# A change to a kernel

A Trainium2 kernel in Tile for eight cores. Each change is traced through the code before it is run; then its result is given, and at the end why.

## The inputs

From the reference program:

~~~python
D_MODEL = 1024
BATCH = 1
SEQ = 1024
DEPTH = 1
ATTN_HEADS = 8
ATTN_HEAD_DIM = 64
ATTN_V_DIM = 2 * ATTN_HEAD_DIM
ATTN_WIDTH = ATTN_HEADS * 2 * ATTN_HEAD_DIM
Q_BLOCK = 128
CONV_WIDTH = 512
CONV_K = 3
POOL_WINDOWS = (2, 4, 8, 16)
POOL_GROUP = 128
POOL_WIDTH = POOL_GROUP * len(POOL_WINDOWS)
N_BRANCH = 3
D_FF = -(-8 * D_MODEL // (3 * 256)) * 256
EPS = 1e-6
OFF_Q = 0
OFF_K = OFF_Q + ATTN_WIDTH
OFF_V = OFF_K + ATTN_WIDTH
OFF_CB = OFF_V + ATTN_WIDTH
OFF_CC = OFF_CB + CONV_WIDTH
OFF_CH = OFF_CC + CONV_WIDTH
OFF_POOL = OFF_CH + CONV_WIDTH
OFF_GATE = OFF_POOL + POOL_WIDTH
IN_COLS = OFF_GATE + N_BRANCH * D_MODEL
kernel_name = "hybrid_diffattn_conv_pool_gated"
_drawn_inputs = setup_float32
def setup_float32(seed: int = 0) -> dict:
    key = jax.random.key(0)
    ks = jax.random.split(key, 24)
    f32 = jnp.float32
    nrm = lambda k, shape, fan_in: jax.random.normal(k, shape, f32) * fan_in ** -0.5
    gain = lambda k, shape: 1.0 + 0.02 * jax.random.normal(k, shape, f32)
    L, D = DEPTH, D_MODEL
    return {
        "x": jax.random.normal(ks[0], (BATCH, SEQ, D), f32),
        "g_pre_mix": gain(ks[1], (L, D)),
        "w_in": nrm(ks[2], (L, D, IN_COLS), D),
        "b_gate": 0.02 * jax.random.normal(ks[3], (L, N_BRANCH * D), f32),
        "lambda_q1": 0.1 * jax.random.normal(ks[4], (L, ATTN_HEAD_DIM), f32),
        "lambda_k1": 0.1 * jax.random.normal(ks[5], (L, ATTN_HEAD_DIM), f32),
        "lambda_q2": 0.1 * jax.random.normal(ks[6], (L, ATTN_HEAD_DIM), f32),
        "lambda_k2": 0.1 * jax.random.normal(ks[7], (L, ATTN_HEAD_DIM), f32),
        "subln_g": gain(ks[8], (L, ATTN_V_DIM)),
        "w_attn_proj": nrm(ks[9], (L, ATTN_WIDTH, D), ATTN_WIDTH),
        "conv_w": nrm(ks[10], (L, CONV_K, CONV_WIDTH), CONV_K),
        "w_conv_proj": nrm(ks[11], (L, CONV_WIDTH, D), CONV_WIDTH),
        "pool_w": nrm(ks[12], (L, len(POOL_WINDOWS), POOL_GROUP, POOL_GROUP), POOL_GROUP),
        "pool_scale": 1.0 + 0.1 * jax.random.normal(ks[13], (L, POOL_WIDTH), f32),
        "w_pool_proj": nrm(ks[14], (L, POOL_WIDTH, D), POOL_WIDTH),
        "w_out": nrm(ks[15], (L, D, D), D),
        "g_post_mix": gain(ks[16], (L, D)),
        "g_pre_ffn": gain(ks[17], (L, D)),
        "w_gate_up": nrm(ks[18], (L, D, 2 * D_FF), D),
        "w_down": nrm(ks[19], (L, D_FF, D), D_FF),
        "g_post_ffn": gain(ks[20], (L, D)),
    }
def setup_float32(seed=0):
    import zlib
    import numpy as np
    out = dict(_drawn_inputs(seed))
    spreads = {}
    factors = {'b_gate': 8.0,
     'lambda_k1': 4.161,
     'lambda_q2': 4.429,
     'subln_g': 6.254,
     'g_post_mix': 3.472,
     'g_pre_ffn': 3.462,
     'g_post_ffn': 18.538,
     'pool_scale': 2.692}
    for name, (base, spread) in spreads.items():
        noise = np.random.default_rng([zlib.crc32(name.encode()), seed]).standard_normal(out[name].shape)
        drawn = base * np.exp(spread * noise) if base else spread * noise
        out[name] = __import__('jax').numpy.asarray(drawn.astype(out[name].dtype))
    for name, factor in factors.items():
        out[name] = (out[name] * factor).astype(out[name].dtype)
    return out
def setup_inputs():
    return {k: jnp.asarray(v).astype(jnp.bfloat16) for k, v in setup_float32(0).items()}
~~~

## The kernel

This version passes the check below. Lines that stand in the diff are not repeated here, as marked.

~~~python
import numpy as np
from concourse import mybir
import concourse.bass as bass
BF = mybir.dt.bfloat16
F32 = mybir.dt.float32
AF = mybir.ActivationFunctionType
ALU = mybir.AluOpType
AX = mybir.AxisListType
ET = mybir.EngineType
G8 = [list(range(8))]
EPS = 1e-6
NEG = -30000.0
OFF_Q, OFF_K, OFF_V = 0, 1024, 2048
# ... lines 14 to 37 stand in the diff
    with (
        tc.sbuf_pool(name="big", bufs=1) as big,
        tc.sbuf_pool(name="mix", bufs=1) as mix,
        tc.sbuf_pool(name="con", bufs=1) as con,
        tc.sbuf_pool(name="tmp", bufs=2) as tmp,
        tc.psum_pool(name="ps", bufs=1) as psp,
    ):
        def bt(shape, dt, name, off):
            return big.tile(shape, dt, name=name, offset=off)
        def mt(shape, dt, name, off, **kw):
            return mix.tile(shape, dt, name=name, offset=off, **kw)
        def ps1(shape=(128, 512), dt=F32):
# ... lines 50 to 56 stand in the diff
        wcp = bt([128, 4, 1024], BF, "wcp", 64 * KB)
        wpp = bt([128, 4, 1024], BF, "wpp", 72 * KB)
        wo = bt([128, 8, 1024], BF, "wo", 80 * KB)
# ... lines 60 to 109 stand in the diff
        sync.dma_start(out=xown[:], in_=x_in[bass.ds(pid * 128, 128), :])
        for nm_, t_ in (("w_attn_proj", wap), ("w_out", wo)):
            for hf_ in range(2):
                sync.dma_start(out=t_[:, hf_ * 4:(hf_ + 1) * 4, :],
# ... lines 114 to 126 stand in the diff
            pool.tensor_tensor(out=dst, in0=dst, in1=mhalf[:], op=ALU.pow)
        cols = con.tile([128, 32], F32, name="cols")
# ... lines 129 to 135 stand in the diff
        gprec = con.tile([128, 8], F32, name="gprec")
        def small_g():
            p = ps1((128, 32), BF)
            pe.transpose(p[:, 0:8], rows[0:8, :], ident[0:8, 0:8])
            dve.tensor_copy(out=gprec[:], in_=p[:, 0:8])
        def small_rest():
            p = ps1((128, 32), BF)
# ... lines 143 to 155 stand in the diff
            dve.tensor_scalar(out=subs[:], in0=cols[:, R_SUB:R_SUB + 1], scalar1=0.8, scalar2=None, op0=ALU.mult)
# ... lines 157 to 182 stand in the diff
        def proj_T(col, h):
            p = ps1()
# ... lines 185 to 196 stand in the diff
                s = 4 * h + j
# ... lines 198 to 244 stand in the diff
        def S(i):
            W = (i + 1) * 128
            if i < 4:
                s = ps2()
                sc = [s[:, 0:W], s[:, 512:512 + W]]
            else:
                sc = [ps2()[:, 0:W] for _ in range(2)]
            for c in range(2):
                for n0 in range(0, W, 512):
                    n = min(512, W - n0)
                    pe.matmul(sc[c][:, n0:n0 + n], qT[c * 64:(c + 1) * 64, i * 128:W], kT[c * 64:(c + 1) * 64, n0:n0 + n],
                              start=True, stop=(n0 + n < W))
            for c in range(2):
                pe.matmul(sc[c][:, i * 128:W], ident[:], maskn[:], start=False, stop=True)
            nm = tmp.tile([128, 2], F32, name="nm")
            ll = tmp.tile([128, 2], F32, name="ll")
            if i < 4:
                dve.tensor_reduce(out=nm[:], in_=s[:].rearrange("p (c w) -> p c w", c=2)[:, :, 0:W], axis=AX.X, op=ALU.max, negate=True)
            Ps = []
            for c in range(2):
                if i >= 4:
                    dve.tensor_reduce(out=nm[:, c:c + 1], in_=sc[c], axis=AX.X, op=ALU.max, negate=True)
                P = big.tile([128, 1024], BF, name=f"P{c}", tag=f"P{c}", offset=(T + 6 + 4 * c) * KB, bufs=2)
                act.activation(out=P[:, :W], in_=sc[c], func=AF.Exp, bias=nm[:, c:c + 1], accum_out=ll[:, c:c + 1])
# ... lines 269 to 298 stand in the diff
                nb = min(4, i + 1 - j0)
                p = ps1()
                for jj in range(nb):
                    for c in range(2):
                        pe.matmul(p[:, jj * 128:(jj + 1) * 128], Ps[c][:, (j0 + jj) * 128:(j0 + jj + 1) * 128], D[:, c, :],
                                  start=(c == 0), stop=(c == 1))
                d = PTt[:, j0:j0 + nb, :].rearrange("p a b -> p (a b)")
                if j0:
                    act.copy(out=d, in_=p[:, :nb * 128])
                else:
                    dve.tensor_copy(out=d, in_=p[:, :nb * 128])
        def PV(i):
            PTt = st_[i]
            o = ps1((128, 128))
            for j in range(i + 1):
                pe.matmul(o[:], PTt[:, j, :], V[:, j, :], start=(j == 0), stop=(j == i))
            oj = tmp.tile([128, 128], F32, name="oj")
            os_ = tmp.tile([128, 1], F32, name="os")
            orr = tmp.tile([128, 1], F32, name="orr")
            act.activation(out=oj[:], in_=o[:], func=AF.Square, accum_out=os_[:])
            rstd_of(orr[:], os_[:], 128)
            y = tmp.tile([128, 128], BF, name="y")
            dve.tensor_scalar(out=y[:], in0=o[:], scalar1=orr[:], scalar2=float(np.sqrt(128.0)), op0=ALU.mult, op1=ALU.mult)
            st_[i] = y
        def Y(i):
# ... lines 324 to 360 stand in the diff
        gus = guf + gul
        wd = [bt([128, 4, 1024], BF, f"wd{k}", (48 + 8 * k) * KB) for k in (2, 3, 0, 1)]
        wd.append(bt([128, 4, 1024], BF, "wd4", 80 * KB))
        wd.append(bt([128, 2, 1024], BF, "wd5", 88 * KB))
# ... lines 365 to 449 stand in the diff
                pgu = []
                for u in range(2):
                    p = ps1()
                    for j in range(nb):
                        for k in range(8):
                            pe.matmul(p[:, j * 128:(j + 1) * 128], gus[b][:, k, u, j * 128:(j + 1) * 128], hT[:, k, :],
                                      start=(k == 0), stop=(k == 7))
                    pgu.append(p)
                n = nb * 128
                t = tmp.tile([128, 512], F32, name="ft", tag="f32s", bufs=2)
                act.activation(out=t[:, :n], in_=pgu[0][:, :n], func=AF.Tanh, scale=0.5)
                t2 = tmp.tile([128, 512], F32, name="ft2", tag="f32s", bufs=2)
# ... lines 462 to 478 stand in the diff
            for n in range(2):
                s = slice(n * 512, (n + 1) * 512)
                dve.scalar_tensor_tensor(out=ob[:, s], in0=fg[:, s], scalar=st[:, 15:16], in1=xm[:, s], op0=ALU.mult, op1=ALU.add)
                inc = cc.remote_dma_broadcast_einops(oall[n][:], ob[:, s], remote_sem=cc.sems[n], repeat="R p c -> S p R c")
                cc.wait_inc(cc.sems[n], inc, acquire=[oall[n][:]])
        for n in range(2):
            sync.dma_start(out=out[0].rearrange("(r p) c -> p r c", p=128)[:, :, n * 512:(n + 1) * 512], in_=oall[n][:])
~~~

## The check

Each version is built for the chip and then run in the instruction-level simulator with its race detector on. The run must end, and the outputs must be finite and agree with the reference within bounds. A version can fail by a data race, a semaphore race, a deadlock, NaN or inf, wrong values, a read of memory that it has not written, or a refusal by the build. The simulator fills memory that was never written with NaN and refuses most reads of bytes that still belong to an earlier tile. Tile gives a tile its slot at its first write; tiles of one tag take their slots in the order in which the code first writes them, while other ready work may be reordered; a deadlock over slots is found when the kernel is built.

## Change 1, to the kernel above

~~~diff
--- before.py
+++ after.py
@@ -14,24 +14,31 @@
 OFF_CB, OFF_CC, OFF_CH, OFF_POOL, OFF_GATE = 3072, 3584, 4096, 4608, 5120
 DFF = 2816
 KB = 1024
+PIECES = ((0, 512), (512, 256), (768, 256))
 def input_shard_spec():
     return {}
-def _pool_table():
-    t = np.zeros((8, 64, 20), np.float32)
+def _bands():
+    bf = mybir.dt.np(BF)
+    t = np.zeros((8, 128, 8, 128), np.float64)
+    a = np.arange(128)
+    dist = a[None, :] - a[:, None]
     for r in range(8):
         w = 2 ** (r // 2 + 1)
-        t[r, :, 0] = float(w >= 4)
-        t[r, :, 1] = float(w >= 8)
-        t[r, :, 2] = float(w >= 16)
-        t[r, :, 3] = 1.0 / w
-        for j in range(16):
-            t[r, :, 4 + j] = w / min(j + 1, w)
-    return t
+        t[r, :, 0] = dist == 1
+        t[r, :, 1] = dist == 2
+        t[r, :, 2] = dist + 128 == 1
+        t[r, :, 3] = dist + 128 == 2
+        t[r, :, 4] = ((dist >= 0) & (dist < w)) / w - (dist == 0)
+        t[r, :, 5] = (dist + 128 < w) / w
+        first = ((dist >= 0) & (dist < w)) / np.minimum(a + 1, w)[None, :] - (dist == 0)
+        t[r, :, 6] = first.astype(bf).astype(np.float64)
+        t[r, :, 7] = first - t[r, :, 6]
+    return t.astype(bf)
 def kernel(tc, ins, outs):
     nc = tc.nc
     out = outs[0]
     sync, act, dve, pool, pe = nc.sync, nc.scalar, nc.vector, nc.gpsimd, nc.tensor
-    ptab = nc.inline_tensor(_pool_table(), name="pool_table")
+    btab = nc.inline_tensor(_bands(), name="band_table")
     w_in = ins["w_in"][0]
     x_in = ins["x"][0]
     pid = sync.partition_id()
@@ -50,7 +57,8 @@
             return psp.tile(list(shape), dt, name="b1", tag="b1", bufs=4)
         def ps2():
             return psp.tile([128, 1024], F32, name="b2", tag="b2", bufs=2)
-        xs = bt([128, 8, 1024], BF, "xs", 0)
+        xsh = [bt([128, 4, 1024], BF, f"xs{h}", 8 * h * KB) for h in range(2)]
+        xs = lambda i: xsh[i // 4][:, i % 4, :]
         xT = bt([128, 8, 1024], BF, "xT", 16 * KB)
         wi = bt([128, 8, 1024], BF, "wi", 32 * KB)
         wap = bt([128, 8, 1024], BF, "wap", 48 * KB)
@@ -60,50 +68,57 @@
         guf = [bt([128, 8, 2, 512], BF, f"gu{b}", (96 + 16 * b) * KB) for b in range(3)]
         T = 144
         def ld_x(i):
-            sync.dma_start(out=xs[:, i, :], in_=x_in[i * 128:(i + 1) * 128, :])
+            sync.dma_start(out=xs(i), in_=x_in[i * 128:(i + 1) * 128, :])
         def ld_w(dst0, n, src0, mul):
             sync.dma_start(
                 out=wi[:, :, dst0:dst0 + n],
                 in_=w_in[:, bass.ds(pid * mul + src0, n)].rearrange("(k p) n -> p k n", p=128),
             )
         rows = con.tile([32, 128], BF, name="rows")
-        R_GPRE, R_GFFN, R_PSC, R_BG, R_SUB, R_CW, R_LAM = 0, 8, 16, 20, 23, 24, 27
+        R_GPRE, R_GFFN, R_PSC, R_BG, R_SUB, R_LAM = 0, 8, 16, 20, 23, 24
         pool.memset(rows[:], 0.0)
         ident = con.tile([128, 128], BF, name="ident")
         maskn = con.tile([128, 128], BF, name="maskn")
         pool.memset(ident[:], 0.0)
         pool.affine_select(out=ident[:], in_=ident[:], compare_op=ALU.not_equal, fill=1.0,
                            base=0, pattern=[[-1, 128]], channel_multiplier=1)
+        ones = con.tile([128, 128], F32, name="ones")
+        pool.memset(ones[:], 1.0)
         mhalf = con.tile([128, 1], F32, name="mhalf")
         pool.memset(mhalf[:], -0.5)
-        ld_x(0)
-        ld_x(1)
-        sync.dma_start(out=rows[R_GPRE:R_GPRE + 8, :], in_=ins["g_pre_mix"][0].rearrange("(c p) -> c p", p=128))
-        ld_x(2)
-        ld_x(3)
+        def row(r, src, n=1, w=128):
+            sync.dma_start(out=rows[r:r + n, 0:w], in_=src)
+        vec = lambda nm: ins[nm][0].rearrange("(c p) -> c p", p=128)
+        row(R_GPRE, vec("g_pre_mix"), 8)
+        for i in range(4):
+            ld_x(i)
         ld_w(0, 128, OFF_Q, 128)
+        row(R_SUB, ins["subln_g"][0:1, :])
         ld_w(128, 128, OFF_K, 128)
+        row(R_LAM, ins["lambda_q1"][0:1, :], 1, 64)
         ld_w(256, 128, OFF_V, 128)
-        sync.dma_start(out=rows[R_PSC:R_PSC + 4, :], in_=ins["pool_scale"][0].rearrange("(c p) -> c p", p=128))
-        sync.dma_start(out=rows[R_BG:R_BG + 3, :], in_=ins["b_gate"][0][bass.ds(pid * 384, 384)].rearrange("(c p) -> c p", p=128))
-        sync.dma_start(out=rows[R_GFFN:R_GFFN + 8, :], in_=ins["g_pre_ffn"][0].rearrange("(c p) -> c p", p=128))
-        sync.dma_start(out=rows[R_SUB:R_SUB + 1, :], in_=ins["subln_g"][0:1, :])
-        sync.dma_start(out=rows[R_CW:R_CW + 3, 0:64], in_=ins["conv_w"][0][:, bass.ds(pid * 64, 64)])
-        for j, n in enumerate(("lambda_q1", "lambda_k1", "lambda_q2", "lambda_k2")):
-            sync.dma_start(out=rows[R_LAM + j:R_LAM + j + 1, 0:64], in_=ins[n][0:1, :])
-        for i in range(4, 8):
+        row(R_LAM + 1, ins["lambda_k1"][0:1, :], 1, 64)
+        ld_w(384, 64, OFF_CB, 64)
+        row(R_LAM + 2, ins["lambda_q2"][0:1, :], 1, 64)
+        ld_w(448, 64, OFF_POOL, 64)
+        row(R_LAM + 3, ins["lambda_k2"][0:1, :], 1, 64)
+        ld_w(512, 64, OFF_CC, 64)
+        row(R_PSC, vec("pool_scale"), 4)
+        ld_w(576, 64, OFF_CH, 64)
+        row(R_BG, ins["b_gate"][0][bass.ds(pid * 384, 384)].rearrange("(c p) -> c p", p=128), 3)
+        ld_x(4)
+        row(R_GFFN, vec("g_pre_ffn"), 8)
+        for i in range(5, 8):
             ld_x(i)
-        ld_w(384, 64, OFF_CB, 64)
-        ld_w(448, 64, OFF_POOL, 64)
-        ld_w(512, 64, OFF_CC, 64)
-        ld_w(576, 64, OFF_CH, 64)
         ld_w(640, 384, OFF_GATE, 384)
-        ptb = con.tile([128, 20], F32, name="ptb")
-        sync.dma_start(out=ptb[64:128, :], in_=ptab[bass.ds(pid, 1), :, :].rearrange("o c n -> (o c) n"))
+        cwb = con.tile([128, 3, 64], BF, name="cwb")
+        sync.dma_start(out=cwb[:], in_=ins["conv_w"][0:1, :, bass.ds(pid * 64, 64)].to_broadcast([128, 3, 64]))
+        bands = mt([128, 8, 128], BF, "bands", 23 * KB)
+        sync.dma_start(out=bands[:], in_=btab[bass.ds(pid, 1), :, :, :].rearrange("o p a b -> (o p) a b"))
         xown = con.tile([128, 1024], BF, name="xown")
         gpm = con.tile([128, 1024], BF, name="gpm")
         gpf = con.tile([128, 1024], BF, name="gpf")
-        poolw = con.tile([128, 4, 128], BF, name="poolw")
+        poolw = mt([128, 4, 128], BF, "poolw", 25 * KB)
         sync.dma_start(out=poolw[:], in_=ins["pool_w"][0].rearrange("g c d -> c g d"))
         sync.dma_start(out=wcp[:], in_=ins["w_conv_proj"][0].rearrange("(k p) n -> p k n", p=128))
         sync.dma_start(out=wpp[:], in_=ins["w_pool_proj"][0].rearrange("(k p) n -> p k n", p=128))
@@ -114,13 +129,15 @@
                                in_=ins[nm_][0][hf_ * 512:(hf_ + 1) * 512, :].rearrange("(k p) n -> p k n", p=128))
         sync.dma_start(out=gpm[:], in_=ins["g_post_mix"][0:1, :].to_broadcast([128, 1024]))
         sync.dma_start(out=gpf[:], in_=ins["g_post_ffn"][0:1, :].to_broadcast([128, 1024]))
+        for t in (gpm, gpf):
+            pool.tensor_scalar(out=t[:], in0=t[:], scalar1=32.0, scalar2=None, op0=ALU.mult)
         wgu = ins["w_gate_up"][0]
         def ld_gu(t, b):
             n = min(512, DFF - b * 512)
             for u in range(2):
                 sync.dma_start(out=t[:, :, u, :n],
                                in_=wgu[:, u * DFF + b * 512:u * DFF + b * 512 + n].rearrange("(k p) n -> p k n", p=128))
-        for b in range(3):
+        for b in range(2):
             ld_gu(guf[b], b)
         def rstd_of(dst, ss, n):
             pool.tensor_scalar(out=dst, in0=ss, scalar1=n * EPS, scalar2=None, op0=ALU.add)
@@ -129,7 +146,6 @@
         gpre = cols[:, R_GPRE:R_GPRE + 8]
         gffn = cols[:, R_GFFN:R_GFFN + 8]
         psc = cols[:, R_PSC:R_PSC + 4]
-        cw = cols[0:64, R_CW:R_CW + 3]
         bgh = con.tile([128, 3], F32, name="bgh")
         subs = con.tile([128, 1], F32, name="subs")
         nlam = con.tile([128, 1], F32, name="nlam")
@@ -143,13 +159,11 @@
             pe.transpose(p[:], rows[:], ident[0:32, 0:32])
             dve.tensor_copy(out=cols[:], in_=p[:])
             lp = con.tile([64, 2], F32, name="lp")
-            ones = con.tile([64, 128], F32, name="ones")
-            pool.memset(ones[:], 1.0)
             for j in range(2):
                 pool.tensor_tensor(out=lp[:, j:j + 1], in0=cols[0:64, R_LAM + 2 * j:R_LAM + 2 * j + 1],
                                    in1=cols[0:64, R_LAM + 2 * j + 1:R_LAM + 2 * j + 2], op=ALU.mult)
             p = ps1((128, 2))
-            pe.matmul(p[:], ones[:], lp[:], start=True, stop=True)
+            pe.matmul(p[:], ones[0:64, :], lp[:], start=True, stop=True)
             lexp = con.tile([128, 2], F32, name="lexp")
             act.activation(out=lexp[:], in_=p[:], func=AF.Exp)
             dve.scalar_tensor_tensor(out=nlam[:], in0=lexp[:, 1:2], scalar=-0.2, in1=lexp[:, 0:1], op0=ALU.add, op1=ALU.subtract)
@@ -157,26 +171,55 @@
             dve.tensor_scalar(out=bgh[:], in0=cols[:, R_BG:R_BG + 3], scalar1=0.5, scalar2=None, op0=ALU.mult)
         xss = con.tile([128, 8], F32, name="xss")
         xr = con.tile([128, 8], F32, name="xr")
-        def xnorm(h):
-            for i in range(4 * h, 4 * h + 4):
-                junk = tmp.tile([128, 1024], BF, name="junk")
-                if i % 2 == 0:
-                    act.activation(out=junk[:], in_=xs[:, i, :], func=AF.Square, accum_out=xss[:, i:i + 1])
-                else:
-                    dve.scalar_tensor_tensor(out=junk[:], in0=xs[:, i, :], scalar=1.0, in1=xs[:, i, :],
-                                             op0=ALU.mult, op1=ALU.mult, accum_out=xss[:, i:i + 1])
-                rstd_of(xr[:, i:i + 1], xss[:, i:i + 1], 1024)
-                dve.tensor_scalar(out=xs[:, i, :], in0=xs[:, i, :], scalar1=xr[:, i:i + 1], scalar2=32.0, op0=ALU.mult, op1=ALU.mult)
-        def xtrans(h):
+        Rb = bt([128, 512], F32, "Rb", 4 * KB)
+        dg = bt([128, 4, 128], F32, "dg", 6 * KB)
+        def fold(lo, n, mul=1.0):
+            for k in range(8):
+                d = wi[:, k, lo:lo + n]
+                dve.tensor_scalar(out=d, in0=d, scalar1=gprec[:, k:k + 1], scalar2=mul, op0=ALU.mult, op1=ALU.mult)
+        def sq(i, eng):
+            junk = tmp.tile([128, 1024], BF, name="junk")
+            if eng is act:
+                act.activation(out=junk[:], in_=xs(i), func=AF.Square, accum_out=xss[:, i:i + 1])
+            else:
+                dve.scalar_tensor_tensor(out=junk[:], in0=xs(i), scalar=1.0, in1=xs(i),
+                                         op0=ALU.mult, op1=ALU.mult, accum_out=xss[:, i:i + 1])
+        def rs4(h):
+            s = slice(4 * h, 4 * h + 4)
+            pool.tensor_scalar(out=xr[:, s], in0=xss[:, s], scalar1=1024 * EPS, scalar2=None, op0=ALU.add)
+            pool.tensor_tensor(out=xr[:, s], in0=xr[:, s], in1=mhalf[:].to_broadcast([128, 4]), op=ALU.pow)
+        def xfirst():
+            for i in range(4):
+                pt = ps1((128, 1024), BF)
+                for c in range(8):
+                    pe.transpose(pt[:, c * 128:(c + 1) * 128], xsh[0][:, i, c * 128:(c + 1) * 128], ident[:])
+                sq(i, act)
+                dve.tensor_copy(out=xT[:, :, i * 128:(i + 1) * 128], in_=pt[:].rearrange("p (a b) -> p a b", a=8))
+            rs4(0)
+            pool.tensor_scalar(out=xr[:, 0:4], in0=xr[:, 0:4], scalar1=32.0, scalar2=None, op0=ALU.mult)
+        def rmm():
+            for i in range(4):
+                dve.tensor_scalar(out=dg[:, i, :], in0=ident[:], scalar1=xr[:, i:i + 1], scalar2=None, op0=ALU.mult)
+            p = ps1()
+            for i in range(4):
+                pe.matmul(p[:, i * 128:(i + 1) * 128], ones[:], dg[:, i, :], start=True, stop=True)
+            act.copy(out=Rb[:], in_=p[:])
+        def xnorm1():
+            for i in range(4, 8):
+                sq(i, act if i % 2 else dve)
+            rs4(1)
+            for i in range(4, 8):
+                dve.tensor_scalar(out=xs(i), in0=xs(i), scalar1=xr[:, i:i + 1], scalar2=32.0, op0=ALU.mult, op1=ALU.mult)
+        def xtrans1():
             for c in range(8):
                 pt = ps1((128, 512), BF)
                 for j in range(4):
-                    pe.transpose(pt[:, j * 128:(j + 1) * 128], xs[:, 4 * h + j, c * 128:(c + 1) * 128], ident[:])
-                d = xT[:, c, h * 512:(h + 1) * 512]
+                    pe.transpose(pt[:, j * 128:(j + 1) * 128], xsh[1][:, j, c * 128:(c + 1) * 128], ident[:])
+                d = xT[:, c, 512:1024]
                 if c % 2:
-                    dve.tensor_scalar(out=d, in0=pt[:], scalar1=gprec[:, c:c + 1], scalar2=None, op0=ALU.mult)
+                    dve.tensor_copy(out=d, in_=pt[:])
                 else:
-                    act.activation(out=d, in_=pt[:], func=AF.Copy, scale=gprec[:, c:c + 1])
+                    act.copy(out=d, in_=pt[:])
         qT = bt([128, 1024], BF, "qT", (T + 0) * KB)
         kT = bt([128, 1024], BF, "kT", (T + 2) * KB)
         V = bt([128, 8, 128], BF, "V", (T + 4) * KB)
@@ -185,12 +228,15 @@
             for k in range(8):
                 pe.matmul(p[:], wi[:, k, col:col + 128], xT[:, k, h * 512:(h + 1) * 512], start=(k == 0), stop=(k == 7))
             return p
-        def q_(h):
-            p = proj_T(0, h)
-            act.activation(out=qT[:, h * 512:(h + 1) * 512], in_=p[:], func=AF.Copy, scale=0.125)
-        def k_(h):
-            p = proj_T(128, h)
-            dve.tensor_copy(out=kT[:, h * 512:(h + 1) * 512], in_=p[:])
+        def qk(h, col, dst):
+            p = proj_T(col, h)
+            d = dst[:, h * 512:(h + 1) * 512]
+            if h == 0:
+                return lambda: dve.tensor_tensor(out=d, in0=p[:], in1=Rb[:], op=ALU.mult)
+            if col:
+                dve.tensor_copy(out=d, in_=p[:])
+            else:
+                act.copy(out=d, in_=p[:])
         def v_(h):
             p = ps1()
             for j in range(4):
@@ -198,47 +244,68 @@
                 for k in range(8):
                     pe.matmul(p[:, j * 128:(j + 1) * 128], xT[:, k, s * 128:(s + 1) * 128], wi[:, k, 256:384],
                               start=(k == 0), stop=(k == 7))
-            act.copy(out=V[:, 4 * h:4 * h + 4, :], in_=p[:].rearrange("p (a b) -> p a b", a=4))
-        cA = bt([128, 1040], F32, "cA", 0)
-        cB = bt([128, 1040], F32, "cB", 4160)
-        cC = bt([128, 1040], F32, "cC", 8320)
-        cps = bt([128, 8, 128], BF, "cps", 12480)
-        U = lambda t, sh: t[64:128, 16 - sh:1040 - sh]
-        L = lambda t, sh=0: t[0:64, 16 - sh:1040 - sh]
-        def cp_a(h):
-            p = proj_T(384, h)
-            act.copy(out=cA[:, 16 + h * 512:16 + (h + 1) * 512], in_=p[:])
-        def cp_b(h):
-            sl = slice(16 + h * 512, 16 + (h + 1) * 512)
-            p = proj_T(512, h)
-            act.copy(out=cB[0:64, sl], in_=p[64:128, :])
-            dve.tensor_tensor(out=cC[0:64, sl], in0=p[0:64, :], in1=cB[0:64, sl], op=ALU.mult)
-        def cp_zero():
-            pool.memset(cA[:, 0:16], 0.0)
-            pool.memset(cB[:, 0:16], 0.0)
-            pool.memset(cC[:, 0:16], 0.0)
-        def conv_ew():
-            dve.tensor_scalar(out=L(cB), in0=L(cC, 2), scalar1=cw[:, 0:1], scalar2=None, op0=ALU.mult)
-            dve.scalar_tensor_tensor(out=L(cB), in0=L(cC, 1), scalar=cw[:, 1:2], in1=L(cB), op0=ALU.mult, op1=ALU.add)
-            dve.scalar_tensor_tensor(out=L(cB), in0=L(cC), scalar=cw[:, 2:3], in1=L(cB), op0=ALU.mult, op1=ALU.add)
-            pool.tensor_tensor(out=cps[0:64].rearrange("p a b -> p (a b)"), in0=L(cB), in1=L(cA), op=ALU.mult)
-        def pool_ew():
-            pool.tensor_tensor(out=U(cB, 0), in0=U(cA, 0), in1=U(cA, 1), op=ALU.add)
-            dve.scalar_tensor_tensor(out=U(cC, 0), in0=U(cB, 2), scalar=ptb[64:128, 0:1], in1=U(cB, 0), op0=ALU.mult, op1=ALU.add)
-            dve.scalar_tensor_tensor(out=U(cB, 0), in0=U(cC, 4), scalar=ptb[64:128, 1:2], in1=U(cC, 0), op0=ALU.mult, op1=ALU.add)
-            dve.scalar_tensor_tensor(out=U(cC, 0), in0=U(cB, 8), scalar=ptb[64:128, 2:3], in1=U(cB, 0), op0=ALU.mult, op1=ALU.add)
-            pool.tensor_tensor(out=cC[64:128, 16:32], in0=cC[64:128, 16:32], in1=ptb[64:128, 4:20], op=ALU.mult)
-            dve.scalar_tensor_tensor(out=cps[64:128].rearrange("p a b -> p (a b)"), in0=U(cC, 0), scalar=ptb[64:128, 3:4],
-                                     in1=U(cA, 0), op0=ALU.mult, op1=ALU.subtract)
+            if h:
+                act.copy(out=V[:, 4:8, :], in_=p[:].rearrange("p (a b) -> p a b", a=4))
+            else:
+                for j in range(4):
+                    act.activation(out=V[:, j, :], in_=p[:, j * 128:(j + 1) * 128], func=AF.Copy, scale=xr[:, j:j + 1])
+        GP = bt([128, 8, 128], BF, "GP", 0)
+        Uc = bt([128, 8, 64], F32, "Uc", 2 * KB)
+        UW = bt([128, 3, 8, 64], BF, "UW", 8 * KB)
+        cps = bt([128, 8, 128], BF, "cps", 11 * KB)
+        def cp(h, b):
+            p = ps1()
+            for j in range(2):
+                s = 4 * h + 2 * b + j
+                for k in range(8):
+                    pe.matmul(p[:, j * 256:(j + 1) * 256], xT[:, k, s * 128:(s + 1) * 128], wi[:, k, 384:640],
+                              start=(k == 0), stop=(k == 7))
+            hc = tmp.tile([128, 2, 64], F32, name="hc")
+            s0 = 4 * h + 2 * b
+            pv = p[:].rearrange("p (a b) -> p a b", a=2)
+            if h:
+                act.copy(out=GP[:, s0:s0 + 2, :], in_=pv[:, :, 0:128])
+                act.copy(out=hc[:], in_=pv[:, :, 192:256])
+                dve.tensor_tensor(out=Uc[:, s0:s0 + 2, :], in0=pv[:, :, 128:192], in1=hc[:], op=ALU.mult)
+            else:
+                for j in range(2):
+                    r = xr[:, s0 + j:s0 + j + 1]
+                    act.activation(out=GP[:, s0 + j, :], in_=pv[:, j, 0:128], func=AF.Copy, scale=r)
+                    act.activation(out=hc[:, j, :], in_=pv[:, j, 192:256], func=AF.Copy, scale=r)
+                for j in range(2):
+                    r = xr[:, s0 + j:s0 + j + 1]
+                    dve.scalar_tensor_tensor(out=Uc[:, s0 + j, :], in0=pv[:, j, 128:192], scalar=r, in1=hc[:, j, :],
+                                             op0=ALU.mult, op1=ALU.mult)
+        def taps():
+            for j in range(3):
+                pool.tensor_tensor(out=UW[:, j], in0=Uc[:], in1=cwb[:, j:j + 1, :].to_broadcast([128, 8, 64]), op=ALU.mult)
+        def convpool():
+            f = lambda t: t.rearrange("p a b -> p (a b)")
+            p = ps1()
+            pe.matmul(p[:], ident[:], f(UW[:, 2]), start=True, stop=False)
+            pe.matmul(p[:], bands[:, 0, :], f(UW[:, 1]), start=False, stop=False)
+            pe.matmul(p[:], bands[:, 1, :], f(UW[:, 0]), start=False, stop=False)
+            pe.matmul(p[:, 64:], bands[:, 2, :], f(UW[:, 1, 0:7]), start=False, stop=False)
+            pe.matmul(p[:, 64:], bands[:, 3, :], f(UW[:, 0, 0:7]), start=False, stop=True)
+            dve.tensor_tensor(out=cps[:, :, 0:64], in0=p[:].rearrange("p (a b) -> p a b", a=8), in1=GP[:, :, 0:64], op=ALU.mult)
+            p = ps1()
+            pe.matmul(p[:, 0:64], bands[:, 6, :], GP[:, 0, 64:128], start=True, stop=False)
+            pe.matmul(p[:, 0:64], bands[:, 7, :], GP[:, 0, 64:128], start=False, stop=True)
+            p3 = p[:].rearrange("p (a b) -> p a b", a=8)
+            pe.matmul(p3[:, 1:8, :], bands[:, 4, :], GP[:, 1:8, 64:128], start=True, stop=False)
+            pe.matmul(p3[:, 1:8, :], bands[:, 5, :], GP[:, 0:7, 64:128], start=False, stop=True)
+            act.copy(out=cps[:, :, 64:128], in_=p3)
         ats = bt([128, 8, 128], BF, "ats", (T + 14) * KB)
         atr = mt([128, 8, 128], BF, "atr", 13 * KB)
-        cpr = mt([128, 8, 128], BF, "cpr", 15 * KB)
+        cpr = mt([128, 2, 512], BF, "cpr", 15 * KB)
         gts = mt([128, 3, 8, 128], BF, "gts", 0)
         gtr = mt([128, 24, 128], BF, "gtr", 17 * KB)
         def gate(h, g):
             p = proj_T(640 + g * 128, h)
             t = tmp.tile([128, 512], F32, name="gt", tag="f32s", bufs=2)
-            act.activation(out=t[:], in_=p[:], func=AF.Tanh, scale=0.5, bias=bgh[:, g:g + 1])
+            if h == 0:
+                dve.tensor_tensor(out=t[:], in0=p[:], in1=Rb[:], op=ALU.mult)
+            act.activation(out=t[:], in_=p[:] if h else t[:], func=AF.Tanh, scale=0.5, bias=bgh[:, g:g + 1])
             dve.tensor_scalar(out=gts[:, g, 4 * h:4 * h + 4, :].rearrange("p a b -> p (a b)"), in0=t[:],
                               scalar1=0.5, scalar2=0.5, op0=ALU.mult, op1=ALU.add)
         st_ = {}
@@ -269,30 +336,12 @@
                 Ps.append(P)
             rr = tmp.tile([128, 2], F32, name="rr")
             dve.reciprocal(out=rr[:], in_=ll[:])
+            st_[i] = (Ps, rr)
+        def PT(i):
+            Ps, rr = st_[i]
             D = tmp.tile([128, 2, 128], BF, name="D")
             dve.tensor_scalar(out=D[:, 0, :], in0=ident[:], scalar1=rr[:, 0:1], scalar2=None, op0=ALU.mult)
             dve.tensor_scalar(out=D[:, 1, :], in0=ident[:], scalar1=rr[:, 1:2], scalar2=nlam[:], op0=ALU.mult, op1=ALU.mult)
-            st_[i] = (Ps, D)
-        def PTg(i, j0):
-            Ps, D = st_[i]
-            if j0 == 0:
-                PT = mix.tile([128, 8, 128], BF, name="PT", tag="PT", offset=6 * KB, bufs=2)
-                st_[i] = (Ps, D, PT)
-            else:
-                PT = st_[i][2]
-            nb = min(4, i + 1 - j0)
-            p = ps1()
-            for jj in range(nb):
-                for c in range(2):
-                    pe.matmul(p[:, jj * 128:(jj + 1) * 128], Ps[c][:, (j0 + jj) * 128:(j0 + jj + 1) * 128], D[:, c, :],
-                              start=(c == 0), stop=(c == 1))
-            d = PT[:, j0:j0 + nb, :].rearrange("p a b -> p (a b)")
-            if j0:
-                act.copy(out=d, in_=p[:, :nb * 128])
-            else:
-                dve.tensor_copy(out=d, in_=p[:, :nb * 128])
-        def PT(i):
-            Ps, D = st_[i]
             PTt = mix.tile([128, 8, 128], BF, name="PT", tag="PT", offset=6 * KB, bufs=2)
             st_[i] = PTt
             for j0 in range(0, i + 1, 4):
@@ -324,37 +373,89 @@
             yt = ps1((128, 128), BF)
             pe.transpose(yt[:], st_[i][:], ident[:])
             act.activation(out=ats[:, i, :], in_=yt[:], func=AF.Copy, scale=subs[:])
+        st = con.tile([128, 16], F32, name="st")
+        cc2 = mt([128, 4, 128], BF, "cc2", 10 * KB)
+        pp2 = mt([128, 4, 128], BF, "pp2", 11 * KB)
+        pq = mt([128, 4, 128], BF, "pq", 12 * KB)
+        v3 = lambda t: t.rearrange("p (a b) -> p a b", b=128)
+        m1 = mt([128, 1024], F32, "m1", 23 * KB)
+        m2 = mt([128, 1024], F32, "m2", 0)
+        mT = mt([128, 8, 128], BF, "mT", 4 * KB)
+        def projD(wt, yt, nk, use):
+            for h in range(2):
+                p = ps1()
+                for d in range(4):
+                    for k in range(nk):
+                        pe.matmul(p[:, d * 128:(d + 1) * 128], wt[:, k, (4 * h + d) * 128:(4 * h + d + 1) * 128], yt[:, k, :],
+                                  start=(k == 0), stop=(k == nk - 1))
+                use(h, p)
+        def cptrans():
+            for dst, lo in ((pp2, 64), (cc2, 0)):
+                p = ps1((128, 512), BF)
+                for j in range(4):
+                    pe.transpose(p[:, j * 128:(j + 1) * 128], cpr[:, lo // 64, j * 128:(j + 1) * 128], ident[:])
+                if lo:
+                    act.copy(out=dst[:].rearrange("p a b -> p (a b)"), in_=p[:])
+                else:
+                    dve.tensor_copy(out=dst[:].rearrange("p a b -> p (a b)"), in_=p[:])
+            p = ps1()
+            for g in range(4):
+                pe.matmul(p[:, g * 128:(g + 1) * 128], poolw[:, g, :], pp2[:, g, :], start=True, stop=True)
+            dve.tensor_tensor(out=pq[:], in0=v3(p[:]), in1=psc.rearrange("p (a o) -> p a o", o=1).to_broadcast([128, 4, 128]), op=ALU.mult)
+        def cproj():
+            def use(h, p):
+                dve.tensor_tensor(out=v3(m1[:])[:, 4 * h:4 * h + 4], in0=v3(p[:]), in1=gtr[:, 8 + 4 * h:12 + 4 * h, :], op=ALU.mult)
+            projD(wcp, cc2, 4, use)
+        def pproj():
+            def use(h, p):
+                sl = slice(512 * h, 512 * h + 512)
+                dve.tensor_tensor(out=v3(m2[:])[:, 4 * h:4 * h + 4], in0=v3(p[:]), in1=gtr[:, 16 + 4 * h:20 + 4 * h, :], op=ALU.mult)
+                pool.tensor_tensor(out=m1[:, sl], in0=m1[:, sl], in1=m2[:, sl], op=ALU.add)
+            projD(wpp, pq, 4, use)
         with tc.collective(replica_groups=G8, shared_outs=[cpr[:], atr[:], gtr[:]], sems=3) as cc:
             with tc.manual_schedule(engines={ET.PE}):
                 small_g()
-                xnorm(0)
-                xtrans(0)
-                q_(0); k_(0); v_(0)
-                small_rest()
-                xnorm(1)
+                xfirst()
+                fold(0, 128, 0.125)
+                fq = qk(0, 0, qT)
+                rmm()
+                fq()
+                fold(128, 128)
+                qk(0, 128, kT)()
+                fold(256, 128)
                 pool.memset(maskn[:], 0.0)
                 pool.affine_select(out=maskn[:], in_=maskn[:], compare_op=ALU.is_ge, fill=NEG,
                                    base=0, pattern=[[-1, 128]], channel_multiplier=1)
                 S(0)
-                xtrans(1)
-                cp_zero()
-                S(1); PT(0); q_(1); PV(0); k_(1)
-                S(2); PT(1); Y(0); v_(1); PV(1)
-                S(3); cp_a(0); PT(2); Y(1); cp_b(0); PV(2)
-                S(4); cp_a(1); PT(3); Y(2); cp_b(1); PV(3)
-                conv_ew()
-                pool_ew()
-                inc = cc.remote_dma_broadcast_einops(cpr[:], cps[:], remote_sem=cc.sems[0], rearrange="R p S c -> S p R c")
+                v_(0)
+                small_rest()
+                S(1)
+                fold(384, 256)
+                PT(0); cp(0, 0)
+                S(2); PV(0); cp(0, 1); PT(1)
+                xnorm1()
+                fold(640, 384)
+                S(3); Y(0); PV(1); gate(0, 0)
+                PT(2); xtrans1(); Y(1); PV(2)
+                qk(1, 0, qT); PT(3); qk(1, 128, kT); Y(2)
+                S(4); PV(3); v_(1)
+                S(5); Y(3); cp(1, 0); PT(4); cp(1, 1); PV(4)
+                taps()
+                S(6); Y(4); gate(0, 1); PT(5); gate(0, 2); PV(5)
+                S(7); Y(5); convpool(); gate(1, 0); PT(6)
+                inc = cc.remote_dma_broadcast_einops(cpr[:].rearrange("p t (r c) -> p t r c", r=8), cps[:].rearrange("p s (t c) -> p s t c", t=2),
+                                                      remote_sem=cc.sems[0], rearrange="R p S t c -> S p t R c")
                 cc.wait_inc(cc.sems[0], inc, acquire=[cpr[:]])
-                gate(0, 0)
-                S(5); PT(4); Y(3); gate(0, 1); PV(4)
-                S(6); gate(0, 2); PT(5); Y(4); gate(1, 0); PV(5)
-                S(7); gate(1, 1); PT(6); Y(5); gate(1, 2); PV(6)
+                gate(1, 1); PV(6)
+                gate(1, 2)
                 inc = cc.remote_dma_broadcast_einops(gtr[:].rearrange("p (r g) c -> p r g c", g=3), gts[:], remote_sem=cc.sems[2], rearrange="R p g S c -> S p R g c")
                 cc.wait_inc(cc.sems[2], inc, acquire=[gtr[:]])
-                PT(7); Y(6); PV(7); Y(7)
+                PT(7); Y(6); cptrans(); PV(7); cproj(); Y(7)
                 inc = cc.remote_dma_broadcast_einops(atr[:], ats[:], remote_sem=cc.sems[1], rearrange="R p S c -> S p R c")
                 cc.wait_inc(cc.sems[1], inc, acquire=[atr[:]])
+                pproj()
+        dve.tensor_copy(out=guf[2][0:1, 0, 0, 0:1], in_=atr[0:1, 0, 0:1])
+        ld_gu(guf[2], 2)
         gul = [bt([128, 8, 2, 512 if b < 2 else 256], BF, f"gu{3 + b}", 16 * b * KB) for b in range(3)]
         for b in range(3):
             ld_gu(gul[b], 3 + b)
@@ -365,85 +466,65 @@
         for k in range(6):
             n = 4 if k < 5 else 2
             sync.dma_start(out=wd[k][:], in_=ins["w_down"][0][k * 512:k * 512 + n * 128, :].rearrange("(k p) n -> p k n", p=128))
-        st = con.tile([128, 16], F32, name="st")
-        sj = tmp.tile([128, 1024], BF, name="junk")
-        act.activation(out=sj[:], in_=xown[:], func=AF.Square, accum_out=st[:, 0:1])
-        for t in (gpm, gpf):
-            pool.tensor_scalar(out=t[:], in0=t[:], scalar1=32.0, scalar2=None, op0=ALU.mult)
-        cc2 = mt([128, 4, 128], BF, "cc2", 10 * KB)
-        pp2 = mt([128, 4, 128], BF, "pp2", 11 * KB)
-        cv = cpr[:].rearrange("p (j e) c -> p j e c", e=2)
-        for e in range(2):
-            pool.tensor_copy(out=pp2[e * 64:(e + 1) * 64], in_=cv[64:128, :, e, :])
-            pool.tensor_copy(out=cc2[e * 64:(e + 1) * 64], in_=cv[0:64, :, e, :])
-        v3 = lambda t: t[:].rearrange("p (a b) -> p a b", a=8)
-        m1 = mt([128, 1024], F32, "m1", 23 * KB)
-        m2 = mt([128, 1024], F32, "m2", 0)
-        mT = mt([128, 8, 128], BF, "mT", 4 * KB)
-        pq = mt([128, 4, 128], BF, "pq", 12 * KB)
-        def projD(wt, yt, nk):
-            p = ps2()
-            for d in range(8):
-                for k in range(nk):
-                    pe.matmul(p[:, d * 128:(d + 1) * 128], wt[:, k, d * 128:(d + 1) * 128], yt[:, k, :],
-                              start=(k == 0), stop=(k == nk - 1))
-            return p
         with tc.manual_schedule(engines={ET.PE}):
-            p = ps1()
-            for g in range(4):
-                pe.matmul(p[:, g * 128:(g + 1) * 128], poolw[:, g, :], pp2[:, g, :], start=True, stop=True)
-            for g in range(4):
-                dve.tensor_scalar(out=pq[:, g, :], in0=p[:, g * 128:(g + 1) * 128], scalar1=psc[:, g:g + 1], scalar2=None, op0=ALU.mult)
-            p = projD(wcp, cc2, 4)
-            dve.tensor_tensor(out=v3(m1), in0=v3(p), in1=gtr[:, 8:16, :], op=ALU.mult)
-            p = projD(wpp, pq, 4)
-            dve.tensor_tensor(out=v3(m2), in0=v3(p), in1=gtr[:, 16:24, :], op=ALU.mult)
-            dve.tensor_tensor(out=m1[:], in0=m1[:], in1=m2[:], op=ALU.add)
-            p = projD(wap, atr, 8)
-            for q in range(4):
-                s = slice(q * 256, (q + 1) * 256)
-                g = slice(2 * q, 2 * q + 2)
-                dve.tensor_tensor(out=v3(m2)[:, g], in0=v3(p)[:, g], in1=gtr[:, g, :], op=ALU.mult)
-                dve.tensor_tensor(out=mT[:, g, :].rearrange("p a b -> p (a b)"), in0=m1[:, s], in1=m2[:, s], op=ALU.add)
-            mx = ps2()
-            mg = mt([128, 1024], F32, "mg", 0)
+            def use(h, p):
+                for q in range(2):
+                    s = slice(512 * h + 256 * q, 512 * h + 256 * q + 256)
+                    g = slice(4 * h + 2 * q, 4 * h + 2 * q + 2)
+                    dve.tensor_tensor(out=v3(m2[:])[:, g], in0=v3(p[:])[:, 2 * q:2 * q + 2], in1=gtr[:, g, :], op=ALU.mult)
+                    dve.tensor_tensor(out=mT[:, g, :].rearrange("p a b -> p (a b)"), in0=m1[:, s], in1=m2[:, s], op=ALU.add)
+            projD(wap, atr, 8, use)
+            sj = tmp.tile([128, 1024], BF, name="junk")
+            act.activation(out=sj[:], in_=xown[:], func=AF.Square, accum_out=st[:, 0:1])
+            mg = mt([128, 1024], BF, "mg", 0)
             xm = mt([128, 1024], F32, "xm", 10 * KB)
-            hn = mt([128, 1024], BF, "hn", 6 * KB)
             hT = mt([128, 8, 128], BF, "hT", 8 * KB)
-            for n in range(2):
-                s = slice(n * 512, (n + 1) * 512)
+            sx = con.tile([128, 3, 4], F32, name="sx")
+            sm = con.tile([128, 4], F32, name="sm")
+            D2 = mt([128, 2, 128], BF, "D2", 6 * KB)
+            for n, (lo, w) in enumerate(PIECES):
+                s = slice(lo, lo + w)
+                p = ps1()
                 for k in range(8):
-                    pe.matmul(mx[:, s], mT[:, k, :], wo[:, k, s], start=(k == 0), stop=(k == 7))
+                    pe.matmul(p[:, :w], mT[:, k, :], wo[:, k, s], start=(k == 0), stop=(k == 7))
                 sj = tmp.tile([128, 512], BF, name="junk")
-                act.activation(out=sj[:], in_=mx[:, s], func=AF.Square, accum_out=st[:, 1 + n:2 + n])
-                dve.tensor_tensor(out=mg[:, s], in0=mx[:, s], in1=gpm[:, s], op=ALU.mult)
+                act.activation(out=sj[:, :w], in_=p[:, :w], func=AF.Square, accum_out=sx[:, 0, n:n + 1])
+                dve.tensor_tensor(out=mg[:, s], in0=p[:, :w], in1=gpm[:, s], op=ALU.mult)
                 sj = tmp.tile([128, 512], BF, name="junk")
-                act.activation(out=sj[:], in_=mg[:, s], func=AF.Square, accum_out=st[:, 3 + n:4 + n])
+                act.activation(out=sj[:, :w], in_=mg[:, s], func=AF.Square, accum_out=sx[:, 1, n:n + 1])
                 sj = tmp.tile([128, 512], BF, name="junk")
-                dve.scalar_tensor_tensor(out=sj[:], in0=mg[:, s], scalar=2.0, in1=xown[:, s], op0=ALU.mult, op1=ALU.mult,
-                                         accum_out=st[:, 5 + n:6 + n])
-            pool.tensor_scalar(out=st[:, 7:8], in0=st[:, 1:2], scalar1=st[:, 2:3], scalar2=1024 * EPS, op0=ALU.add, op1=ALU.add)
-            pool.tensor_tensor(out=st[:, 7:8], in0=st[:, 7:8], in1=mhalf[:], op=ALU.pow)
-            for n in range(2):
-                s = slice(n * 512, (n + 1) * 512)
-                dve.scalar_tensor_tensor(out=xm[:, s], in0=mg[:, s], scalar=st[:, 7:8], in1=xown[:, s], op0=ALU.mult, op1=ALU.add)
-            pool.tensor_tensor(out=st[:, 8:9], in0=st[:, 3:4], in1=st[:, 4:5], op=ALU.add)
-            pool.tensor_tensor(out=st[:, 9:10], in0=st[:, 5:6], in1=st[:, 6:7], op=ALU.add)
-            pool.tensor_scalar(out=st[:, 10:11], in0=st[:, 8:9], scalar1=st[:, 7:8], scalar2=st[:, 9:10], op0=ALU.mult, op1=ALU.add)
-            pool.tensor_scalar(out=st[:, 11:12], in0=st[:, 10:11], scalar1=st[:, 7:8], scalar2=st[:, 0:1], op0=ALU.mult, op1=ALU.add)
-            rstd_of(st[:, 12:13], st[:, 11:12], 1024)
+                dve.scalar_tensor_tensor(out=sj[:, :w], in0=mg[:, s], scalar=2.0, in1=xown[:, s], op0=ALU.mult, op1=ALU.mult,
+                                         accum_out=sx[:, 2, n:n + 1])
+                if n == 1:
+                    for j in range(3):
+                        pool.tensor_scalar(out=sm[:, j:j + 1], in0=sx[:, j, 0:1], scalar1=sx[:, j, 1:2],
+                                           scalar2=0.0 if j else 1024 * EPS, op0=ALU.add, op1=ALU.add)
+                    pool.tensor_scalar(out=st[:, 0:1], in0=st[:, 0:1], scalar1=1024 * EPS, scalar2=None, op0=ALU.add)
+            pool.tensor_tensor(out=st[:, 1:2], in0=sm[:, 0:1], in1=sx[:, 0, 2:3], op=ALU.add)
+            pool.tensor_tensor(out=st[:, 1:2], in0=st[:, 1:2], in1=mhalf[:], op=ALU.pow)
+            dve.tensor_tensor(out=sm[:, 1:3], in0=sm[:, 1:3], in1=sx[:, 1:3, 2], op=ALU.add)
+            r1 = st[:, 1:2]
+            pool.tensor_scalar(out=st[:, 2:3], in0=sm[:, 1:2], scalar1=r1, scalar2=sm[:, 2:3], op0=ALU.mult, op1=ALU.add)
+            pool.tensor_scalar(out=st[:, 3:4], in0=st[:, 2:3], scalar1=r1, scalar2=st[:, 0:1], op0=ALU.mult, op1=ALU.add)
+            pool.tensor_tensor(out=st[:, 4:5], in0=st[:, 3:4], in1=mhalf[:], op=ALU.pow)
+            r2 = st[:, 4:5]
+            dve.tensor_scalar(out=D2[:, 0, :], in0=ident[:], scalar1=r2, scalar2=32.0, op0=ALU.mult, op1=ALU.mult)
+            dve.tensor_scalar(out=D2[:, 1, :], in0=D2[:, 0, :], scalar1=r1, scalar2=None, op0=ALU.mult)
             for q in range(2):
-                s = slice(q * 512, (q + 1) * 512)
-                dve.tensor_scalar(out=hn[:, s], in0=xm[:, s], scalar1=st[:, 12:13], scalar2=32.0, op0=ALU.mult, op1=ALU.mult)
-                pt = ps1((128, 512), BF)
+                pt = ps1()
                 for j in range(4):
-                    pe.transpose(pt[:, j * 128:(j + 1) * 128], hn[:, (4 * q + j) * 128:(4 * q + j + 1) * 128], ident[:])
+                    c = slice((4 * q + j) * 128, (4 * q + j + 1) * 128)
+                    pe.matmul(pt[:, j * 128:(j + 1) * 128], xown[:, c], D2[:, 0, :], start=True, stop=False)
+                    pe.matmul(pt[:, j * 128:(j + 1) * 128], mg[:, c], D2[:, 1, :], start=False, stop=True)
                 for j in range(4):
                     c = 4 * q + j
-                    if j % 2:
+                    if j >= 2:
                         dve.tensor_scalar(out=hT[:, c, :], in0=pt[:, j * 128:(j + 1) * 128], scalar1=gffn[:, c:c + 1], scalar2=None, op0=ALU.mult)
                     else:
                         act.activation(out=hT[:, c, :], in_=pt[:, j * 128:(j + 1) * 128], func=AF.Copy, scale=gffn[:, c:c + 1])
+            for n in range(2):
+                s = slice(n * 512, (n + 1) * 512)
+                dve.scalar_tensor_tensor(out=xm[:, s], in0=mg[:, s], scalar=r1, in1=xown[:, s], op0=ALU.mult, op1=ALU.add)
             hf = mt([128, 22, 128], BF, "hf", 17 * KB)
             for b in range(6):
                 nb = 4 if b < 5 else 2
@@ -462,17 +543,19 @@
                 dve.scalar_tensor_tensor(out=t2[:, :n], in0=t[:, :n], scalar=1.0, in1=pgu[0][:, :n], op0=ALU.add, op1=ALU.mult)
                 dve.scalar_tensor_tensor(out=hf[:, 4 * b:4 * b + nb, :].rearrange("p a b -> p (a b)"), in0=t2[:, :n], scalar=0.5,
                                          in1=pgu[1][:, :n], op0=ALU.mult, op1=ALU.mult)
-            ff = ps2()
             fg = mt([128, 1024], F32, "fg", 0)
             ob = mt([128, 1024], BF, "ob", 4 * KB)
-            for n in range(2):
-                s = slice(n * 512, (n + 1) * 512)
+            for n, (lo, w) in enumerate(PIECES):
+                s = slice(lo, lo + w)
+                p = ps1()
                 for f in range(22):
-                    pe.matmul(ff[:, s], hf[:, f, :], wd[f // 4][:, f % 4, s], start=(f == 0), stop=(f == 21))
+                    pe.matmul(p[:, :w], hf[:, f, :], wd[f // 4][:, f % 4, s], start=(f == 0), stop=(f == 21))
                 sj = tmp.tile([128, 512], BF, name="junk")
-                act.activation(out=sj[:], in_=ff[:, s], func=AF.Square, accum_out=st[:, 13 + n:14 + n])
-                dve.tensor_tensor(out=fg[:, s], in0=ff[:, s], in1=gpf[:, s], op=ALU.mult)
-        pool.tensor_scalar(out=st[:, 15:16], in0=st[:, 13:14], scalar1=st[:, 14:15], scalar2=1024 * EPS, op0=ALU.add, op1=ALU.add)
+                act.activation(out=sj[:, :w], in_=p[:, :w], func=AF.Square, accum_out=st[:, 5 + n:6 + n])
+                dve.tensor_tensor(out=fg[:, s], in0=p[:, :w], in1=gpf[:, s], op=ALU.mult)
+                if n == 1:
+                    pool.tensor_scalar(out=st[:, 8:9], in0=st[:, 5:6], scalar1=st[:, 6:7], scalar2=1024 * EPS, op0=ALU.add, op1=ALU.add)
+        pool.tensor_tensor(out=st[:, 15:16], in0=st[:, 8:9], in1=st[:, 7:8], op=ALU.add)
         pool.tensor_tensor(out=st[:, 15:16], in0=st[:, 15:16], in1=mhalf[:], op=ALU.pow)
         oall = [bt([128, 8, 512], BF, f"oall{n}", (96 + 8 * n) * KB) for n in range(2)]
         with tc.collective(replica_groups=G8, shared_outs=[oall[0][:], oall[1][:]], sems=2) as cc:
~~~

### Trace

1. Hunks in order.
- `_bands` replaces `_pool_table` (bf16, 8 matrices per core).
- `xs` is split into `xsh[0]` (0-8 KiB) and `xsh[1]` (8-16 KiB).
- `ones` is widened, `cwb` added, `bands` (23 KiB) and `poolw` (25 KiB) put in `mix`; DMAs reordered; `guf[2]`'s load delayed.
- `fold`, `xfirst`, `rmm`, `xnorm1`, `xtrans1`: raw x in the first half of xT, gain folded into `wi`, row scale applied later through `Rb` and `xr`.
- `cp`, `taps`, `convpool` work token-major; `cpr` becomes [128,2,512].
- `PT` builds D itself; `cptrans`, `cproj`, `pproj` move into the collective.
- The tail uses `PIECES`, D2 matmuls, `sx`, `sm`.

2. Space, in bytes. big ends at `ats`, 160 KiB = 163840; mix ends at `m1`, 27 KiB = 27648. con, with small tiles rounded to 32: rows, ident, maskn 768; ones 512; mhalf 32; cwb 384; xown, gpm, gpf 6144; cols 128; eight small ones 256; st 64, sx 64, sm 32; 8384 in all. tmp, two buffers each: junk 4096, f32s 4096, D 1024, oj 1024, y 512, hc 1024, five small 320; 12096 in all. The sum is 211968. The Trainium skill puts usable SBUF at about 208 KiB, about 212,800, so roughly 850 remain. The old sum was about 211584 (poolw and ptb out, cwb, hc, sx, sm in), so growth is 384. It fits, tightly.

3. PSUM: b1 has 4 banks and b2 two pairs, 8 together. `ps1((128, 1024), BF)` is 2048 bytes, one bank.

4. Reuse of the low bytes of big. Rb (4-6 KiB) and dg (6-8 KiB) lie on `xsh[0]`, whose last readers are the transposes and `sq` of `xfirst`, before `rmm`. GP (0-2) and Uc (2-4) are first written in `cp(0, 0)`, later still. Is Rb overwritten before `gate(0, 2)`? GP and Uc end at 4 KiB; `gul[0]` comes after the collective. UW (8-11) and cps (11-13) lie on `xsh[1]`, last read in `xtrans1`; `taps()` and `convpool()` follow. No overlap of lifetimes.

5. mix. `bands` 23-25 and `poolw` 25-26 lie under `m1` (23-27). `m1` is first written in `cproj`; bands is last read in `convpool`, poolw in `cptrans`, both earlier. `m2` (0-4) lies on `gts` (0-6), whose last reader is the remote broadcast. Does the overwrite in `pproj` come before those sends have read? Receiving peers' data through `wait_inc` does not prove own sends are finished, but the broadcast names `gts[:]` as its source and so is an accessor that the release depends on. This is the riskiest reuse; the printed lines show no untracked path. xm (10-14) covers cc2, pp2, pq and part of atr, all read before the `wo` matmuls whose results feed it. mg (0-2) follows m2's last read; fg (0-4) follows mg's last read in xm.

6. Normalisation. xr[:, 0:4] becomes 32*(ss+1024*EPS)^-0.5. `rmm`: ones.T @ diag gives Rb[m, n] = xr of token n, so `p*Rb` scales columns properly. `v_` and `cp` have tokens on partitions and use xr as scalar. For blocks 4-7 the x rows are scaled by xr and 32, and no further r is used. The 0.125 sits in `fold(0, 128, 0.125)`. Each fold precedes its matmuls: 0 before fq's projection, 128 before k, 256 before `v_(0)`, 384 before `cp(0, 0)`, 640 before `gate(0, 0)`. Nothing is folded twice.

7. `fq` keeps a b1 slot while `rmm` takes another. The PE never needs fq's slot first: two of four are held. Closed by the four buffers.

8. Attention order. rr, P and ll have two buffers: S(2) needs PT(0), printed earlier; S(3) needs PT(1), earlier; S(5) follows PT(3); S(7) follows PT(5). PTt: PT(2) follows PV(0), PT(3) follows PV(1), PT(7) follows PV(5). y: PV(2) follows Y(0), PV(7) follows Y(5). Second halves: both `qk(1, ...)` precede S(4), and `v_(1)` precedes PV(4). nlam, subs, bgh come from `small_rest`, before PT(0).

9. Bands. dist = output minus input token, and matmul sums over the input partition, so `bands[:, 0]` gives u[t-1] with tap 1 and `bands[:, 1]` u[t-2] with tap 0. The cross-block matrices map blocks 0:7 to `p[:, 64:]`, 448 columns on both sides. Pool: 1/w minus identity is exact in bf16; block 0 uses hi plus lo. Accumulation: conv has one start over all 512 columns. In the pool bank the second start clears bits but not data, and the block-0 group is already finished. Columns 0:64 of conv end without a stop flag of their own, but the last matmul into the bank has `stop=True`; the skill says `last_mm` has no effect on hardware.

10. PSUM sharing in `cp(0, b)`: ScalarE reads block 1 while VectorE might read block 0 of the same bank. Tile serializes a same-bank pair of engines in one tensor. Operands: every VectorE op there has one PSUM input; GpSimd's (`taps`, `rs4`, m1 add) are all SBUF.

11. Exchange. cps viewed (s, t, c) goes to cpr (t, R, c), so `cpr[:, 1, j*128...]` is pool group j and index 0 conv. Transposed, they match poolw's and wcp's rows. gtr's index 3r+g gives attention 0-7, conv 8-15, pool 16-23, as read. Cross-core cycle? cps hangs on `convpool`, gts on gates, both earlier on each PE than `cptrans` and `cproj`; ats follows these. There is no cycle.

12. Tail. sm[0] carries eps, then adds piece 2; r1 and r2 follow the expanded square, with eps in st[0]. sm column 3 is never read. `xown.T @ D2` plus `mg.T @ D2*r1` yields the transposed normalised rows. D2 and mg in bf16 cost about 0.4 percent, plausible against bf16 inputs. st 5, 6, 7 are summed in st 8 and 15, each written first.

13. `guf[2]`: a one-element copy from atr, then the full DMA over it; ordered as a write after write. Its columns are all loaded for b=2 (n=512). gpm and gpf are scaled once, the old scaling being removed.

14. Weighing: no certain fault found. The riskiest access is m2 over gts inside the open collective, closed by the broadcast being a tracked reader of `gts[:]`; next are the roughly 850 bytes of SBUF left, and bf16 rounding. The forecast is a pass.

Verdict before the run: it passes the check (chance of passing: 80 in 100).

### Result

The version passed the check.

## Why change 1 passed

A near version read memory that it had not written, or went out of bounds:

~~~text
concourse.bass_interp.WorkerFailure: Worker process crashed during simulation: 1 (exit code 1), 2 (exit code 1), 3 (exit code 1), 4 (exit code 1), 5 (exit code 1), 6 (exit code 1), 7 (exit code 1), 8 (exit code 1)
Worker 1 raised RuntimeError: Attempt to read data for sbuf tensor nlam_186 (id: 31) accessed memory that's uninitialized
(The other workers' errors are in this exception's `raised`, and on stderr.)
~~~

From that version to this one:

~~~diff
--- before.py
+++ after.py
@@ -337,10 +337,10 @@
             rr = tmp.tile([128, 2], F32, name="rr")
             dve.reciprocal(out=rr[:], in_=ll[:])
+            st_[i] = (Ps, rr)
+        def PT(i):
+            Ps, rr = st_[i]
             D = tmp.tile([128, 2, 128], BF, name="D")
             dve.tensor_scalar(out=D[:, 0, :], in0=ident[:], scalar1=rr[:, 0:1], scalar2=None, op0=ALU.mult)
             dve.tensor_scalar(out=D[:, 1, :], in0=ident[:], scalar1=rr[:, 1:2], scalar2=nlam[:], op0=ALU.mult, op1=ALU.mult)
-            st_[i] = (Ps, D)
-        def PT(i):
-            Ps, D = st_[i]
             PTt = mix.tile([128, 8, 128], BF, name="PT", tag="PT", offset=6 * KB, bufs=2)
             st_[i] = PTt
~~~

The easiest place to break was the first use of `nlam`. The emission order is `S(0)`, `v_(0)`, `small_rest()`, `S(1)`, `PT(0)`, and `nlam` is written only inside `small_rest`, by `dve.scalar_tensor_tensor(out=nlam[:], ...)`. Its reader is `scalar2=nlam[:]`, in the line that builds `D[:, 1, :]`.

In the near version that line stood in `S`, so `S(0)` read `nlam` before any line had written it. Tile draws dependencies from accesses already traced, so a later write cannot serve an earlier read. The message names exactly this tensor: "sbuf tensor nlam_186 ... accessed memory that's uninitialized". That is worker 1's error; all eight workers crashed, and the errors of the other seven are not printed.

In this version `S` ends with `st_[i] = (Ps, rr)`, and `PT` opens with `Ps, rr = st_[i]` and builds `D` there. `PT(0)` stands after `small_rest()`, so the write precedes the first read. The old kernel was protected differently: it built `D` in `S`, but called `small_rest()` before `S(0)`. Change 1 moved that call behind `S(0)`, and the moved `D` lines go with it. The deciding rule comes from the code's order and the message: the bytes of a tile that a VectorE instruction reads, such as `nlam[:]` here, must be written by an earlier traced instruction than that read.

The trace in hindsight. Step 8 decided it: "nlam, subs, bgh come from `small_rest`, before PT(0)", true and exactly the near version's fault, though closed in one clause. Step 2 holds on a recount: "The old sum was about 211584" and "growth is 384" are right. The old con also held `ptb` (96 bytes with padding) and `poolw` (1024); the new one has `ones` on more partitions but in the same 512 bytes, and adds `cwb` 384, `sx` 64, `sm` 32, and `hc` 1024 in tmp, so growth is 1504 - 1120 = 384. Step 5 leaned on the broadcast being a tracked reader of `gts[:]`; the pass agrees with it. The pass also settles the doubt over space, and the doubt over bf16 rounding for this check, not for a chip.

To carry over. When a change moves a setup call later in the emission order, list each tile it writes and check that every reader, including one inside a helper such as `S`, is called after it.
